# A change to a kernel

A Trainium2 kernel in Tile. Each change is traced through the code before it is run; then its result is given, and at the end why.

## The inputs

From the reference program:

~~~python
D_MODEL = 2048
BATCH = 1
SEQ = 256
DEPTH = 1
MEM_LEN = 256
RMS_EPS = 1e-6
MLSTM_HEADS = 4
MLSTM_WIDTH = D_MODEL // 2
MLSTM_V_DIM = MLSTM_WIDTH // MLSTM_HEADS
MLSTM_QK_DIM = MLSTM_V_DIM // 2
MLSTM_QK_WIDTH = MLSTM_HEADS * MLSTM_QK_DIM
MLSTM_CHUNK = 64
GATE_SOFTCAP = 15.0
RWKV_WIDTH = D_MODEL // 2
RWKV_HEAD = 64
RWKV_HEADS = RWKV_WIDTH // RWKV_HEAD
RWKV_DECAY_RANK = 64
RWKV_A_RANK = 64
RWKV_GATE_RANK = 160
RWKV_GN_EPS = 64e-5
MLSTM_COLS = (MLSTM_QK_WIDTH, MLSTM_QK_WIDTH, MLSTM_WIDTH, MLSTM_WIDTH, MLSTM_HEADS, MLSTM_HEADS)
RWKV_COLS = (RWKV_WIDTH, RWKV_WIDTH, RWKV_WIDTH, RWKV_DECAY_RANK, RWKV_A_RANK, RWKV_GATE_RANK)
MLSTM_TOTAL = sum(MLSTM_COLS)
RWKV_TOTAL = sum(RWKV_COLS)
GATE_TOTAL = 2 * D_MODEL
IN_COLS = MLSTM_TOTAL + RWKV_TOTAL + GATE_TOTAL
XATTN_HEADS = 4
XATTN_HEAD_DIM = 128
XATTN_WIDTH = XATTN_HEADS * XATTN_HEAD_DIM
D_FF = 4 * D_MODEL
CONV_WIDTH = 3
kernel_name = "hybrid_mlstm_rwkv7_gated_xattn_convffn"
~~~

The reference program's inputs, by name, type and shape:

~~~text
x: float32 [1, 256, 2048]
mem: float32 [1, 256, 2048]
mix_pre_norm: float32 [1, 2048]
w_in: float32 [1, 2048, 10536]
mlstm_b_i: float32 [1, 4]
mlstm_b_f: float32 [1, 4]
mlstm_head_norm: float32 [1, 1024]
rwkv_mu: float32 [1, 3360]
rwkv_w0: float32 [1, 1024]
rwkv_w_up: float32 [1, 64, 1024]
rwkv_a0: float32 [1, 1024]
rwkv_a_up: float32 [1, 64, 1024]
rwkv_g_up: float32 [1, 160, 1024]
rwkv_k_k: float32 [1, 1024]
rwkv_k_a: float32 [1, 1024]
rwkv_r_k: float32 [1, 16, 64]
rwkv_ln_g: float32 [1, 1024]
rwkv_ln_b: float32 [1, 1024]
w_branch_a: float32 [1, 1024, 2048]
w_branch_b: float32 [1, 1024, 2048]
w_mix_out: float32 [1, 2048, 2048]
mix_post_norm: float32 [1, 2048]
xattn_pre_norm: float32 [1, 2048]
mem_norm: float32 [1, 2048]
xattn_wq: float32 [1, 2048, 512]
xattn_wkv: float32 [1, 2048, 1024]
xattn_wo: float32 [1, 512, 2048]
xattn_post_norm: float32 [1, 2048]
ffn_pre_norm: float32 [1, 2048]
ffn_w_up: float32 [1, 2048, 16384]
ffn_conv_w: float32 [1, 3, 16384]
ffn_conv_b: float32 [1, 16384]
ffn_w_down: float32 [1, 8192, 2048]
ffn_post_norm: float32 [1, 2048]
~~~

## The kernel

This version passes the check below. Parts that the changes do not touch are left out, as marked.

~~~python
import math
from contextlib import ExitStack
import numpy as np
import concourse.bass as bass
import concourse.tile as tile
from concourse import mybir
F32 = mybir.dt.float32
F32R = mybir.dt.float32r
U8 = mybir.dt.uint8
AF = mybir.ActivationFunctionType
ALU = mybir.AluOpType
AX = mybir.AxisListType
P = 128
D = 2048
S = 256
KD = D // P
EPS = 1e-6
GN_EPS = 64e-5
CAP = 15.0
DECAY = -math.exp(-0.5)
DFF = 8192
_COLS = [
    ("mixg", 16), ("xg", 16), ("mg", 16), ("fg", 16), ("hn", 8), ("mu", 27),
    ("a0", 8), ("kk", 8), ("ka", 8), ("rk", 8), ("lng", 8), ("lnb", 8),
    ("postg", 16), ("xpostg", 16), ("fpostg", 16), ("bi", 1), ("bf", 1),
]
PC = {}
_o = 0
for _n, _w in _COLS:
    PC[_n] = _o
    _o += _w
NPAR = _o
_CC = [("id", 128), ("tri", 128), ("bones", 128), ("sm", 64), ("im", 64), ("bd", 64), ("caus", 128)]
CC = {}
_o = 0
for _n, _w in _CC:
    CC[_n] = _o
    _o += _w
NCON = _o
class Meter:
    def __init__(self, eng, fixed, per):
        self.eng, self.fixed, self.per, self.spent = eng, fixed, per, 0.0
    def __getattr__(self, name):
        f = getattr(self.eng, name)
        if name == "dma_start":
            return f
        def call(out, *a, **k):
            n = 1
            for w in out.shape[1:]:
                n *= w
            self.spent += self.fixed + self.per * n
            return f(out, *a, **k)
        return call
class Spread:
    RATE_D, RATE_A, CAP = 720.0, 820.0, 1400.0
    def __init__(self, act, dve):
        self.act, self.dve = act, dve
        self.bulk, self.back, self.chains = [], [], []
        self.cd = self.ca = 0.0
        self.tick = 0
    def _piece(self, s):
        d0, a0 = self.dve.spent, self.act.spent
        try:
            next(s["gen"])
        except StopIteration:
            s["done"] = True
        self.cd -= self.dve.spent - d0
        self.ca -= self.act.spent - a0
        if s["done"]:
            for l in (self.bulk, self.back, self.chains):
                if s in l:
                    l.remove(s)
    def add(self, gen, chain=0, phase=0, back=False):
        s = {"gen": gen, "done": False, "gap": chain, "next": self.tick + phase}
        (self.chains if chain else self.back if back else self.bulk).append(s)
        return s
    def half(self):
        self.tick += 1
        self.cd = min(self.cd + self.RATE_D, self.CAP)
        self.ca = min(self.ca + self.RATE_A, self.CAP)
        if (self.bulk or self.back) and self.cd > 0 and self.ca > 0:
            self._piece((self.bulk or self.back)[0])
        for s in list(self.chains):
            if self.tick >= s["next"] and self.cd > -700 and self.ca > -700:
                self._piece(s)
                s["next"] = self.tick + s["gap"]
    def need(self, s):
        while s and not s["done"]:
            if s in self.bulk:
                self._piece(self.bulk[0])
            elif s in self.back:
                self._piece(self.back[0])
            else:
                self._piece(s)
def layer(tc, d, dbg=None):
    with ExitStack() as ctx:
        ctx.enter_context(tc.manual_schedule())
        _layer(ctx, tc, tc.nc, d, dbg or (lambda n, t: None))
def _layer(ctx, tc, nc, d, dbg):
    act, dve = Meter(nc.scalar, 200.0, 0.83), Meter(nc.vector, 70.0, 1.04)
    pool, pe, sp = nc.gpsimd, nc.tensor, nc.sync
    side = Spread(act, dve)
    cp = ctx.enter_context(tc.tile_pool(name="cp", bufs=1))
    wp = ctx.enter_context(tc.tile_pool(name="wp", bufs=3))
    mp = ctx.enter_context(tc.tile_pool(name="mp", bufs=1))
    pp = ctx.enter_context(tc.tile_pool(name="pp", bufs=4, space=bass.MemoryType.PSUM))
    def U(name, shape=None, dt=F32):
        return mp.tile(shape or [P, 8, S], dt, tag="U", bufs=7, name=name)
    def T2(name, shape=None, dt=F32):
        return mp.tile(shape or [P, 2, S], dt, tag="T2", bufs=6, name=name)
    def EV(name, shape=None):
        return mp.tile(shape or [P, 2, S], F32, tag="ev", bufs=1, name=name)
    def big(name, shape=None, dt=F32):
        return mp.tile(shape or [P, KD, S], dt, tag="big", bufs=2, name=name)
    def hT(name):
        return mp.tile([P, KD, S], F32R, tag="hT", bufs=2, name=name)
    def C(name, tag, shape=None, dt=F32):
        return mp.tile(shape or [P, S], dt, tag=tag, bufs=1, name=name)
    def small(name, shape, bufs=2):
        return mp.tile(shape, F32, tag="sm_" + name, bufs=bufs, name=name)
    def acc(name, shape=None):
        return pp.tile(shape or [P, 512], F32, tag="acc", bufs=4, name=name)
    def aux(name, shape=None):
        return pp.tile(shape or [P, 512], F32, tag="aux", bufs=4, name=name)
    def mm(out, lhsT, rhs, start=True, stop=True):
        pe.matmul(out, lhsT, rhs, start=start, stop=stop, skip_group_check=True)
    x0 = [U("x0"), U("x1")]
    xq = [x0[c // 4][:, c % 4 * 2:c % 4 * 2 + 2] for c in range(8)]
    par = cp.tile([P, NPAR], F32, name="par")
    act.dma_start(par, d["par"])
    con = cp.tile([P, NCON], F32, name="con")
    act.dma_start(con, d["con"])
    up = U("up", [P, 2, 1024])
    gup = U("gup", [P, 2, 1024])
    act.dma_start(up[0:65, 0], d["w_up"])
    act.dma_start(up[64:128, 1], d["a_up"])
    act.dma_start(gup[:, 0], d["g_up"][0:128])
    act.dma_start(gup[0:32, 1], d["g_up"][128:160])
    lm = cp.tile([P, 2, 2, 64], U8, name="lm")
    def pcol(n, i=0, w=1):
        return par[:, PC[n] + i:PC[n] + i + w]
    def ccol(n, w, o=0):
        return con[:, CC[n] + o:CC[n] + o + w]
    ident = ccol("id", 128)
    mhalf = cp.tile([P, 16], F32, name="mhalf")
    pool.memset(mhalf, -0.5)
    act.activation(mhalf[:, 0:1], mhalf[:, 0:1], AF.Copy)
    ones = cp.tile([P, 1], F32, name="ones")
    pool.memset(ones, 1.0)
    om = cp.tile([P, 27], F32, name="om")
    oka = cp.tile([P, 8], F32, name="oka")
    def rstd_of(out, ss, n, eps=EPS):
        v = small("var", [P, 8])[:, 0:out.shape[1]]
        dve.tensor_scalar(v, ss, 1.0 / n, eps, op0=ALU.mult, op1=ALU.add)
        pool.tensor_tensor(out, v, mhalf[:, 0:out.shape[1]], op=ALU.pow)
    def split(hi, lo, src):
        act.copy(hi, src)
        dve.tensor_sub(lo, src, hi)
    def split_gain(hi, lo, src, g):
        act.activation(hi, src, AF.Identity, scale=g)
        dve.scalar_tensor_tensor(lo, src, g, hi, op0=ALU.mult, op1=ALU.subtract)
    def bc(ap, n):
        return ap.unsqueeze(1).broadcast_to((ap.shape[0], n, ap.shape[1]))
    class Stat:
        def __init__(self, name, tag=None):
            self.name, self.tag = name, tag or "ysb1"
            self.rc = cp.tile([P, 2], F32, name=name + "_c")
            self.rb = cp.tile([P, S], F32, tag="strb", bufs=2, name=name + "_b")
            self.n = 0
        def start(self):
            self.acc = C(self.name, self.tag, [P, 2, S])
        def add(self, src, eng=None):
            if self.n == 0:
                self.start()
                act.activation(self.acc, src, AF.Square)
            else:
                q = EV("sq")
                act.activation(q, src, AF.Square)
                (eng or dve).tensor_add(self.acc, self.acc, q)
            self.n += 1
        def finish(self, ps=None):
            ps = ps or aux
            q = ps("st", [P, 2])
            for t in range(2):
                for j in range(2):
                    mm(q[:, t:t + 1], self.acc[:, j, t * P:(t + 1) * P], ones, start=(j == 0), stop=(j == 1))
            rstd_of(self.rc, q, D)
            yield
            q = ps("stb", [P, S])
            for t in range(2):
                mm(q[:, t * P:(t + 1) * P], self.rc[:, t:t + 1].broadcast_to((P, P)), ident)
            dve.tensor_copy(self.rb, q)
            yield
    blocks = []
    def block(kind, srcs, xs, evac, before=None, cols=512, pool_=None, pre=None):
        blocks.append(dict(kind=kind, srcs=srcs, xs=xs, evac=evac, before=before, cols=cols,
                           pool=pool_ or acc, pre=pre, task=None))
        return blocks[-1]
    class Feed:
        def __init__(self):
            self.src = [s for b in blocks for s in b["srcs"]]
            self.raw, self.st, self.nd, self.ns, self.nl = {}, {}, 0, 0, 0
        def dma(self, upto):
            while self.nd <= min(upto, len(self.src) - 1):
                s = self.src[self.nd]
                r = wp.tile(list(s.shape), F32, tag="raw", bufs=3, name="raw")
                sp.dma_start(r, s)
                self.raw[self.nd] = r
                self.nd += 1
        def hi(self, upto):
            while self.ns <= min(upto, len(self.src) - 1):
                self.dma(self.ns)
                r = self.raw[self.ns]
                wh = wp.tile(list(r.shape), F32R, tag="wh", bufs=3, name="wh")
                nc.scalar.copy(wh, r)
                self.st[self.ns] = [wh, None]
                self.ns += 1
        def lo(self, upto):
            self.hi(upto)
            while self.nl <= min(upto, len(self.src) - 1):
                r = self.raw.pop(self.nl)
                wl = wp.tile(list(r.shape), F32R, tag="wl", bufs=3, name="wl")
                nc.vector.tensor_sub(wl, r, self.st[self.nl][0])
                self.st[self.nl][1] = wl
                self.nl += 1
    def run():
        feed = Feed()
        for c in range(8):
            sp.dma_start(xq[c], d["x"][:, c * 2:c * 2 + 2])
            feed.dma(min(c, 2))
        i = 0
        pend = []
        for b in blocks:
            if len(pend) >= 2:
                side.need(pend[-2])
            if b["before"]:
                b["before"]()
            nm = b["cols"] // P
            if b["kind"] == "fm":
                banks = [b["pool"]("fm", [P, 2, S]) for _ in range((nm + 1) // 2)]
            else:
                banks = [b["pool"]("tm") for _ in range(2)]
            nk = sum(s.shape[1] for s in b["srcs"])
            k = 0
            for ci, s in enumerate(b["srcs"]):
                if b["pre"]:
                    b["pre"](ci, feed)
                feed.lo(i + 1)
                feed.hi(i + 2)
                wh, wl = feed.st.pop(i)
                for kj in range(s.shape[1]):
                    xh, xl = b["xs"](k)
                    first, last = k == 0, k == nk - 1
                    if b["kind"] == "fm":
                        for m in range(nm):
# ... lines 256 to 260 left out
                            if nm == 8 and m == 3:
                                side.half()
                                feed.lo(i + 2)
                                feed.dma(i + 5)
# ... lines 265 to 270 left out
                    k += 1
                    side.half()
                    feed.lo(i + 2)
                    feed.dma(i + 5)
                i += 1
            b["task"] = side.add(b["evac"](banks))
            pend.append(b["task"])
    def W(name, blk):
        return [d[name][blk, c] for c in range(d[name].shape[1])]
# ... lines 280 to 282 left out
    def x_piece(c):
        for j in range(2):
            split_gain(hh[:, c * 2 + j], hl[:, c * 2 + j], xq[c][:, j], pcol("mixg", c * 2 + j))
        if c == 0:
            st0.start()
            pool.tensor_mul(st0.acc, xq[c], xq[c])
        else:
            q = EV("sq")
            pool.tensor_mul(q, xq[c], xq[c])
            pool.tensor_add(st0.acc, st0.acc, q)
    def pre_sm(ci, feed):
        if ci == 0:
            x_piece(0)
            feed.lo(0)
        if ci + 1 < 8:
            x_piece(ci + 1)
    def shiftmix(out, pr, mi, rows=slice(0, P)):
        dve.tensor_scalar(out[rows], pr[rows], om[rows, mi:mi + 1], None, op0=ALU.mult)
        dve.scalar_tensor_tensor(out[rows, 1:S], pr[rows, 0:S - 1], pcol("mu", mi)[rows], out[rows, 1:S],
                                 op0=ALU.mult, op1=ALU.add)
    M, tasks = {}, {}
    def sm_evac(ps):
        dve.tensor_scalar(om, pcol("mu", 0, 27), -1.0, 1.0, op0=ALU.mult, op1=ALU.add)
# ... lines 306 to 317 left out
        R = [T2("rows") for _ in range(4)]
        M["rows"] = R
        tasks["gates"] = side.add(gates(), chain=1)
        act.copy(R[0][0:4, 0], pr[32:36, 0])
        act.copy(R[0][0:4, 1], pr[64:68, 0])
# ... lines 323 to 334 left out
        at = U("at")
# ... lines 336 to 358 left out
    def lmask_load():
        lmf = C("lmf", "bkt0", [P, 2, 2, 64])
        act.dma_start(lmf, d["lm"])
        dve.tensor_copy(lm, lmf)
        yield
    cols = cp.tile([P, 8, 4], F32, name="cols")
    enm = cp.tile([P, 2, 4], F32, name="enm")
    CI = {(0, 0): 0, (0, 1): 1, (0, 2): 2, (0, 3): 3, (1, 2): 4, (1, 3): 5}
    def gates():
        RT = M["rows"]
        R = [RT[i // 2][0:4, i % 2] for i in range(8)]
        R4 = [r.rearrange("p (c t) -> p c t", c=4) for r in R]
        dve.tensor_scalar(R[0], R[0], pcol("bi")[0:4], None, op0=ALU.add)
        dve.tensor_scalar(R[1], R[1], pcol("bf")[0:4], None, op0=ALU.add)
        act.activation(RT[0][0:4], RT[0][0:4], AF.Tanh, scale=1.0 / CAP)
        yield
        act.activation(R[2], R[1], AF.Exp, scale=-CAP)
        dve.tensor_scalar(R[0], R[0], CAP, None, op0=ALU.mult)
        dve.tensor_scalar(R[3], R[2], 1.0, None, op0=ALU.add)
        act.activation(R[4], R[3], AF.Ln)
        dve.scalar_tensor_tensor(R[5], R[3], 1.0, R[2], op0=ALU.subtract, op1=ALU.subtract)
        yield
        dve.reciprocal(R[6], R[3])
        dve.tensor_mul(R[5], R[5], R[6])
        dve.scalar_tensor_tensor(R[4], R[4], -1.0, R[5], op0=ALU.mult, op1=ALU.add)
        yield
        src, alt = R4[4], R4[5]
        for s_ in (1, 2, 4, 8, 16, 32):
            dve.tensor_tensor(alt[:, :, s_:64], src[:, :, s_:64], src[:, :, 0:64 - s_], op=ALU.add)
            pool.tensor_copy(alt[:, :, 0:s_], src[:, :, 0:s_])
            src, alt = alt, src
            yield
        b4, fr = src, alt
        cl4 = R4[1]
        dve.tensor_sub(cl4, R4[0], b4)
        src, alt = R4[2], R4[3]
        pool.tensor_copy(src, cl4)
        yield
        for s_ in (1, 2, 4, 8, 16, 32):
            dve.tensor_tensor(alt[:, :, s_:64], src[:, :, s_:64], src[:, :, 0:64 - s_], op=ALU.max)
            pool.tensor_copy(alt[:, :, 0:s_], src[:, :, 0:s_])
            src, alt = alt, src
            yield
        cm4 = src
        g4, m4 = R4[6], R4[7]
        mpv = small("mpv", [4, 4], bufs=1)
        dve.tensor_scalar(g4[:, 0], cm4[:, 0], 0.0, None, op0=ALU.max)
        for c in range(1, 4):
            dve.tensor_add(mpv[:, c:c + 1], g4[:, c - 1, 63:64], b4[:, c - 1, 63:64])
            dve.tensor_scalar(g4[:, c], cm4[:, c], mpv[:, c:c + 1], None, op0=ALU.max)
            yield
        dve.tensor_add(m4, b4, g4)
        wsum = small("wsum", [4, 4, 4], bufs=1)
        bl = b4[:, :, 63]
        for c in range(3):
            pool.tensor_copy(wsum[:, c, c + 1:c + 2], bl[:, c:c + 1])
            for dq in range(c + 2, 4):
                dve.tensor_add(wsum[:, c, dq:dq + 1], wsum[:, c, dq - 1:dq], bl[:, dq - 1:dq])
        yield
        csr = {1: R4[2], 2: R4[3], 3: fr}
        for dq in (1, 2, 3):
            for c in range(4):
                if c < dq:
                    dve.tensor_scalar(csr[dq][:, c], cl4[:, c], wsum[:, c, dq:dq + 1], None, op0=ALU.add)
                elif c < 2 * (dq // 2) + 2:
                    pool.tensor_copy(csr[dq][:, c], cl4[:, c])
            yield
        fl = lambda v: v.rearrange("p c t -> p (c t)")
        q8 = aux("gcol", [P, 8, 4])
        for i, (v, h) in enumerate(((cl4, 0), (csr[1], 0), (csr[2], 0), (csr[3], 0), (csr[2], 1), (csr[3], 1),
                                    (m4, 0), (m4, 1))):
            pe.transpose(q8[:, i], fl(v)[:, h * P:(h + 1) * P], con[0:4, 0:4])
        dve.tensor_copy(cols, q8)
        act.activation(enm, cols[:, 6:8], AF.Exp, scale=-1.0)
        yield
        pw = U("pw", [P, 4, 384])
        M["pw"] = pw
        for h2 in range(2):
            q = aux("gbc", [P, 2, S])
            for j in range(2):
                mm(q[:, j], con[0:4, h2 * 2 + j:h2 * 2 + j + 1].broadcast_to((4, P)), R[6])
            for j in range(2):
                h = h2 * 2 + j
                for (jt, dq), ci in CI.items():
                    o = jt * 256 + dq * 64 - jt * 128
                    dve.tensor_scalar(pw[:, h, o:o + 64], q[:, j, dq * 64:(dq + 1) * 64], cols[:, ci, h:h + 1], 0.0,
                                      op0=ALU.subtract, op1=ALU.max)
                yield
        for h in range(4):
            act.activation(pw[:, h], pw[:, h], AF.Exp, scale=-1.0)
        cm = bc(ccol("caus", 128), 4)
        pool.tensor_mul(pw[:, :, 0:128], pw[:, :, 0:128], cm)
        pool.tensor_mul(pw[:, :, 256:384], pw[:, :, 256:384], cm)
        yield
    pce = cp.tile([P, 8, 4], F32, name="pce")
    def r_evac(hf):
        def gen(ps):
            if hf == 0:
                M["rr"] = U("rr")
            for g in range(2):
                pr = EV("pr")
                dve.tensor_mul(pr, ps[g], bc(st0.rb, 2))
                for j in range(2):
                    p = hf * 4 + g * 2 + j
                    shiftmix(M["rr"][:, p], pr[:, j], p)
                yield
        return gen
    def k_evac(hf):
        def gen(ps):
            if hf == 0:
                M["KR"] = big("KR", [P, 8, 4, 2, 64])
                M["BK"] = big("BK", [P, 8, 4, 2, 64])
            kr = M["BK"].rearrange("p a c s t -> p a (c s t)")
            for g in range(2):
                pr = EV("pr")
                dve.tensor_mul(pr, ps[g], bc(st0.rb, 2))
                for j in range(2):
                    p = hf * 4 + g * 2 + j
                    shiftmix(kr[:, p, 0:S], pr[:, j], 8 + p)
                yield
            for g in range(2):
                tasks["k"] = side.add(k_group(hf * 4 + g * 2), back=True)
            if hf == 1:
                side.add(inverses(), back=True)
        return gen
    def k_group(p0):
        KR, BK, at, lw, rr = M["KR"], M["BK"], M["at"], M["lw"], M["rr"]
        ss = slice(p0, p0 + 2)
        kt = U("kt", [P, 4, 2, S])
        k2, kk, nr, ep = (kt[:, i] for i in range(4))
        kr = BK.rearrange("p a c s t -> p a (c s t)")[:, ss, 0:S]
        f8 = lambda v: v.rearrange("p a (c t) -> p (a c) t", c=4)
        KR8, BK8 = (v[:, ss].rearrange("p a c s t -> p (a c) s t") for v in (KR, BK))
        for j in range(2):
            act.activation(kk[:, j], kr[:, j], AF.Identity, scale=pcol("kk", p0 + j))
        act.activation(nr, kk, AF.Square)
        yield
        q = aux("ssk", [P, 2, S])
        for j in range(2):
            mm(q[:, j], ccol("bones", 128), nr[:, j])
        dve.tensor_scalar(nr, q, 1e-24, None, op0=ALU.max)
        q = aux("cum", [P, 2, S])
        for j in range(2):
            for t in range(2):
                mm(q[:, j, t * P:(t + 1) * P], lw[:, t, (p0 + j) * P:(p0 + j + 1) * P], ccol("tri", 128))
        act.activation(ep, q, AF.Exp)
        yield
        act.activation(nr, nr, AF.Ln)
        act.activation(nr, nr, AF.Exp, scale=-0.5)
        yield
        for j in range(2):
            act.activation(k2[:, j], at[:, p0 + j], AF.Identity, scale=pcol("ka", p0 + j), bias=oka[:, p0 + j:p0 + j + 1])
        dve.tensor_mul(kk, kk, nr)
        pool.tensor_mul(KR8[:, :, 1], f8(rr[:, ss]), f8(ep))
        dve.scalar_tensor_tensor(KR8[:, :, 0, 1:64], f8(kk)[:, :, 1:64], -1.0, f8(ep)[:, :, 0:63],
                                 op0=ALU.mult, op1=ALU.mult)
        pool.tensor_scalar(KR8[:, :, 0, 0], f8(kk)[:, :, 0], -1.0, None, op0=ALU.mult)
        pool.tensor_copy(pce[:, ss], ep.rearrange("p a (c t) -> p a c t", c=4)[:, :, :, 63])
        pool.tensor_mul(k2, kr, k2)
        yield
        act.activation(nr, q, AF.Exp, scale=-1.0)
        dve.tensor_mul(kk, kk, at[:, ss])
        yield
        for e in range(2):
            dve.tensor_mul(BK8[E2[e], :, e], f8(kk)[E2[e]], f8(nr)[E2[e]])
            pool.tensor_mul(BK8[E2[e], :, 1 - e], f8(k2)[E2[e]], f8(nr)[E2[e]])
        yield
        for j in range(2):
            dve.scalar_tensor_tensor(rr[:, p0 + j], rr[:, p0 + j], pcol("rk", p0 + j), k2[:, j], op0=ALU.mult, op1=ALU.mult)
        yield
    def inverses():
        KR, BK = M["KR"], M["BK"]
        comp = C("comp", "ab0", [P, 16, 32])
        L = C("L", "uv0", [P, 16, 2, 16])
        Lf = L.rearrange("p c m i -> p (c m i)")
        pool.memset(L, 0.0)
        for m in range(2):
            pool.memset(Lf[:, m * 16:m * 16 + 15 * 33 + 1:33], 1.0)
        for hc in range(4):
            hf, c0 = hc // 2, hc % 2 * 2
            q = aux("gramA", [P, 2, 4, 64])
            for ci in range(2):
                for j in range(4):
                    for e in range(2):
                        p = hf * 4 + j
                        mm(q[E2[e], ci, j], KR[E2[e], p, c0 + ci, 0], BK[E2[e], p, c0 + ci, e])
            o = comp[:, :, hc * 8:hc * 8 + 8].rearrange("p s u -> p u s")
            for b in range(4):
                v = q.rearrange("p a j s -> p (a j) s")[:, :, b * 16:b * 16 + 16]
                mk = ccol("bd", 1, b * 16)
                if b == 0:
                    dve.tensor_scalar(o, v, mk, None, op0=ALU.mult)
                else:
                    dve.scalar_tensor_tensor(o, v, mk, o, op0=ALU.mult, op1=ALU.add)
            yield
        A = C("A", "ab1", [P, 16, 2, 16])
        flat3 = lambda v: v.rearrange("p a b -> p (a b)")
        flat4 = lambda v: v.rearrange("p a b c -> p (a b c)")
        dve.transpose(flat4(A), flat3(comp))
        tmp = C("tmp", "uv1", [P, 2, 16, 16])
        for i in range(1, 16):
            a = A[:, 0:i, :, i].rearrange("p j m -> p m j").unsqueeze(2).broadcast_to((P, 2, i, i))
            lv = L.rearrange("p c m i -> p m c i")
            dve.tensor_tensor(tmp[:, :, 0:i, 0:i], a, lv[:, :, 0:i, 0:i], op=ALU.mult)
            dve.tensor_reduce(lv[:, :, 0:i, i], tmp[:, :, 0:i, 0:i], axis=AX.X, op=ALU.add)
            if i % 2 == 0 or i > 8:
                yield
        Lt = C("Lt", "ab0", [P, 16, 2, 16])
        act.copy(Lt, L.rearrange("p c m i -> p i m c"))
        M["CM"], M["CT"] = T2("CM", [P, 16, 32]), T2("CT", [P, 16, 32])
        dve.transpose(flat3(M["CM"]), flat4(L))
        dve.transpose(flat3(M["CT"]), flat4(Lt))
        M["inv"] = True
        start_rwkv()
        yield
    def start_rwkv():
        for hf in range(2):
            if M.get("inv") and ("v", hf) in M and hf not in tasks:
                tasks[hf] = side.add(rwkv(hf), chain=2, phase=hf)
    def v_evac(hf):
        def gen(ps):
            if hf == 0:
                M["vT"] = U("vT")
            for g in range(2):
                p0 = hf * 4 + g * 2
                pr = EV("pr")
                dve.tensor_mul(pr, ps[g], bc(st0.rb, 2))
                for j in range(2):
                    shiftmix(M["vT"][:, p0 + j], pr[:, j], 16 + p0 + j)
                yield
            M["v", hf] = True
            start_rwkv()
            tasks["bon", hf] = side.add(bonus(hf), back=True)
        return gen
    def bonus(hf):
        if hf == 0:
            M["bv"] = U("bv")
        for g in range(2):
            p0 = hf * 4 + g * 2
            q = aux("bon", [P, 2, S])
            for j in range(2):
                mm(q[:, j], ccol("bones", 128), M["rr"][:, p0 + j])
            dve.tensor_mul(M["bv"][:, p0:p0 + 2], q, M["vT"][:, p0:p0 + 2])
            yield
    E2 = [slice(0, 64), slice(64, 128)]
    T = [cp.tile([P, 4, 64], F32, name=f"T{hf}") for hf in range(2)]
    def rwkv(hf):
        KR, BK, vT, gT = M["KR"], M["BK"], M["vT"], M["gT"]
        sm, im = ccol("sm", 64), ccol("im", 64)
        p0 = hf * 4
        flat = lambda ap: ap.rearrange("p a t -> p (a t)")
        bd = bc(ccol("bd", 64), 4).rearrange("p j (b s) -> p j b s", b=4)
        def lmask(l, k):
            return bc(lm[:, l, k], 4)
        def heads():
            for j in range(4):
                for e in range(2):
                    yield j, e
        ysb = None
        for c in range(4):
            if c % 2 == 0:
                ysb = C(f"ysb{hf}", f"ysb{hf}", [P, 8, 64])
            q = aux("bkt", [P, 4, 128])
            for j in range(4):
                pe.transpose(q[:, j], flat(BK[:, p0 + j, c]), ident)
            bkt = C("bkt", f"bkt{hf}", [P, 4, 128])
            act.copy(bkt, q)
            gr = C("gr", f"gr{hf}", [P, 2, 4, 64])
            ab = C("ab", f"ab{hf}", [P, 2, 4, 64])
            for e in range(2):
                q = aux("gram", [P, 4, 128])
                for j in range(4):
                    mm(q[:, j], flat(BK[E2[e], p0 + j, c]), flat(KR[E2[e], p0 + j, c]))
                dve.tensor_mul(ab[:, e], q[:, :, 0:64], bc(sm, 4))
                dve.tensor_mul(gr[:, e], q[:, :, 64:128], bc(im, 4))
                yield
            m, mt = C("m", f"m{hf}", [P, 4, 64]), C("mt", f"mt{hf}", [P, 4, 64])
            u0 = hf * 16 + c * 4
            for o, src in ((m, M["CM"]), (mt, M["CT"])):
                v = src[:, :, u0:u0 + 4].rearrange("p s j -> p j s").unsqueeze(2).broadcast_to((P, 4, 4, 16))
                dve.tensor_mul(o.rearrange("p j (b s) -> p j b s", b=4), v, bd)
            uv = C("uv", f"uv{hf}", [P, 2, 4, 64])
            q = aux("vwin", [P, 4, 64])
            for j, e in heads():
                mm(q[E2[1 - e], j], vT[E2[e], p0 + j, c * 64:(c + 1) * 64], con[E2[e], e * 64:e * 64 + 64])
            for e in range(2):
                act.copy(uv[E2[1 - e], e], q[E2[1 - e]])
            yield
            xs_ = C("xs", f"xs{hf}", [P, 4, 64])
            for l in range(2):
                q = aux("lv1", [P, 4, 64])
                for j, e in heads():
                    mm(q[E2[e], j], ab[E2[e], e, j], m[E2[e], j])
                t1 = C("t1", f"t1{hf}", [P, 4, 64])
                act.copy(t1, q)
                if l == 0:
                    q = aux("X", [P, 4, 64])
                    for j, e in heads():
                        mm(q[E2[e], j], ab[E2[1 - e], e, j], uv[E2[1 - e], e, j])
                    act.copy(xs_, q)
                elif c:
                    q = aux("X0", [P, 4, 64])
                    for j, e in heads():
                        mm(q[E2[e], j], KR[E2[e], p0 + j, c, 0], T[hf][E2[e], j])
                    dve.tensor_add(xs_, xs_, q)
                yield
                q = aux("lv2", [P, 2, 4, 64])
                for j, e in heads():
                    if l == 0:
                        mm(q[E2[e], 0, j], mt[E2[e], j], t1[E2[e], j])
                    mm(q[E2[e], 1, j], t1[E2[e], j], mt[E2[e], j])
                if l == 0:
                    dve.copy_predicated(m, lmask(l, 0), q[:, 0])
                dve.copy_predicated(mt, lmask(l, 1), q[:, 1])
                yield
            q = aux("U", [P, 4, 64])
            for j, e in heads():
                mm(q[E2[e], j], mt[E2[e], j], xs_[E2[e], j])
            act.copy(uv[E2[0], 0], q[E2[0]])
            dve.tensor_copy(uv[E2[1], 1], q[E2[1]])
            yield
            if c < 3:
                q2 = aux("Tn", [P, 4, 64])
                for j, e in heads():
                    mm(q2[E2[e], j], bkt[:, j, e * 64:e * 64 + 64], uv[:, e, j])
            cr = E2[c % 2]
            ye = ysb.rearrange("p (a b) v -> p b a v", b=2)
            for e in range(2):
                q = aux("Y", [P, 4, 64])
                for j in range(4):
                    if c:
                        mm(q[cr, j], KR[E2[e], p0 + j, c, 1], T[hf][E2[e], j], stop=False)
                    mm(q[cr, j], gr[:, e, j], uv[:, e, j], start=(c == 0))
                act.copy(ye[cr, e], q[cr])
            if c < 3:
                pcb = pce[:, p0:p0 + 4, c].unsqueeze(2).broadcast_to((P, 4, 64))
                if c:
                    dve.tensor_add(T[hf], T[hf], q2)
                    dve.tensor_mul(T[hf], T[hf], pcb)
                else:
                    dve.tensor_mul(T[hf], q2, pcb)
            yield
            if c % 2 == 0:
                continue
            if c == 1:
                side.need(tasks["bon", hf])
                bv = M["bv"]
            tt = c // 2
            y = ysb
            mean = small("gm", [P, 8])
            dve.tensor_reduce(mean, y, axis=AX.X, op=ALU.add)
            dve.tensor_scalar(mean, mean, -1.0 / 64, None, op0=ALU.mult)
            dve.tensor_add(y, y, mean.unsqueeze(2).broadcast_to((P, 8, 64)))
            yield
            sq = C("gsq", f"bkt{hf}", [P, 8, 64])
            act.activation(sq, y, AF.Square)
            var = small("gv", [P, 8])
            dve.tensor_reduce(var, sq, axis=AX.X, op=ALU.add)
            r = small("gr", [P, 8])
            rstd_of(r, var, 64, GN_EPS)
            yield
            dve.tensor_mul(y, y, r.unsqueeze(2).broadcast_to((P, 8, 64)))
            yield
            q = aux("yT", [P, 4, 128])
            for j in range(4):
                pe.transpose(q[:, j], y[:, j * 2:j * 2 + 2].rearrange("p a b -> p (a b)"), ident)
            z = C("z", f"gr{hf}", [P, 4, 128])
            for j in range(4):
                act.activation(z[:, j], q[:, j], AF.Identity, scale=pcol("lng", p0 + j), bias=pcol("lnb", p0 + j))
            yield
            bvs = bv[:, p0:p0 + 4, tt * P:(tt + 1) * P]
            dve.tensor_add(bvs, bvs, z)
            dve.tensor_mul(bvs, bvs, gT[:, p0:p0 + 4, tt * P:(tt + 1) * P])
            yield
        M["r", hf] = True
        if ("r", 1 - hf) in M:
            tasks["hb"] = side.add(hb_split(), back=True)
    def q_evac(i):
        def gen(ps):
            if i == 0:
                side.need(tasks["k"])
                M["qk"] = U("qk")
            qk = M["qk"]
            for g in range(2):
                o = qk[:, i * 4 + g * 2:i * 4 + g * 2 + 2]
                if i == 0:
                    dve.tensor_mul(o, ps[g], bc(st0.rb, 2))
                else:
                    dve.scalar_tensor_tensor(o, ps[g], 128 ** -0.5, bc(st0.rb, 2), op0=ALU.mult, op1=ALU.mult)
                yield
            if i == 1:
                for h in range(4):
                    q = aux("sc", [P, 384])
                    for jt in range(2):
                        mm(q[:, jt * 256:jt * 256 + 256 - jt * 128], qk[:, 4 + h, jt * 128:(jt + 1) * 128],
                           qk[:, h, jt * 128:256])
                    dve.tensor_mul(M["pw"][:, h], M["pw"][:, h], q)
                    yield
        return gen
    def vm_evac(n):
        def gen(ps):
            if n == 0:
                M["vm"] = U("vm", [P, 2, 1024])
            for t in range(2):
                act.activation(M["vm"][:, t, n * 512:(n + 1) * 512], ps[t], AF.Copy, scale=st0.rc[:, t:t + 1])
            yield
        return gen
    def o_evac(n):
        def gen(ps):
            if n == 0:
                M["so"] = U("so", [P, 2, 1024])
            for t in range(2):
                act.activation(M["so"][:, t, n * 512:(n + 1) * 512], ps[t], AF.Sigmoid, scale=st0.rc[:, t:t + 1])
            yield
            if n == 1:
                yield from mlstm()
        return gen
    def mlstm():
        pw, vm, so = M["pw"], M["vm"], M["so"]
# ... lines 778 to 822 left out
    def hb_split():
        side.need(o1["task"])
        hb = [U(f"hb{i}", dt=F32R) for i in range(2)]
        M["hb"] = hb
        for p2 in range(4):
            s2 = slice(p2 * 2, p2 * 2 + 2)
            split(hb[0][:, s2], hb[1][:, s2], M["bv"][:, s2])
            yield
    def gate_evac(i, cb):
        def gen(ps):
            sg = [T2("sg") for _ in range(2)]
            M["sg", i, cb] = sg
            for g in range(2):
                dve.tensor_mul(sg[g], ps[g], bc(st0.rb, 2))
                act.activation(sg[g], sg[g], AF.Sigmoid)
                yield
        return gen
    def br_evac(i, cb):
        def gen(ps):
            sg = M["sg", i, cb]
            if cb == 0 and i == 0:
                M["pa"] = [U("pa0"), U("pa1")]
            if cb == 0 and i == 1:
                M["mg"] = [big("mgh", dt=F32R), big("mgl", dt=F32R)]
            for g in range(2):
                s2 = slice(cb * 4 + g * 2, cb * 4 + g * 2 + 2)
                pa = M["pa"][cb // 2][:, (cb % 2) * 4 + g * 2:(cb % 2) * 4 + g * 2 + 2]
                if i == 0:
                    dve.tensor_mul(pa, ps[g], sg[g])
                else:
                    dve.tensor_mul(sg[g], ps[g], sg[g])
                    dve.tensor_add(sg[g], sg[g], pa)
                    split(M["mg"][0][:, s2], M["mg"][1][:, s2], sg[g])
                yield
        return gen
    def y_evac(b, st, key, gname):
        def gen(ps):
            if b == 0:
                M[key] = [U("z0"), U("z1")]
            z = M[key][b // 2]
            for g in range(2):
                st.add(ps[g])
                for j in range(2):
                    m = (b % 2) * 4 + g * 2 + j
                    act.activation(z[:, m], ps[g][:, j], AF.Copy, scale=pcol(gname, b * 4 + g * 2 + j))
                yield
        return gen
# ... lines 870 to 872 left out
        def part(v, k2):
            return v[k2 // 4][:, (k2 % 4) * 2:(k2 % 4) * 2 + 2]
# ... lines 875 to 893 left out
    for hf in range(2):
        block("fm", W("w_in", hf), xs0, r_evac(hf))
    for hf in range(2):
        block("fm", W("w_in", 2 + hf), xs0, k_evac(hf))
    for hf in range(2):
        block("fm", W("w_in", 4 + hf), xs0, v_evac(hf))
    def drain_bulk():
        while side.bulk:
            side._piece(side.bulk[0])
    block("fm", W("w_in", 6), xs0, q_evac(0))
    block("fm", W("w_in", 7), xs0, q_evac(1), before=lambda: [side.need(tasks[n]) for n in ("gates", ("bon", 0), ("bon", 1))])
    for n in range(2):
        block("tm", W("w_in", 8 + n), xs0, vm_evac(n))
    for n in range(2):
        o1 = block("tm", W("w_in", 10 + n), xs0, o_evac(n))
    def need_hb():
        for hf in range(2):
            side.need(tasks[hf])
        side.need(tasks["hb"])
    sty = Stat("sty")
    stm = Stat("stm", "ysb0")
# ... lines 915 to 929 left out
    def start_mem():
        tasks["mem"] = side.add(mem_prep(), chain=4)
    def gated(i, cb, before):
        xs = lambda k: (M[("ha", "hb")[i]][0][:, k], M[("ha", "hb")[i]][1][:, k])
        return block("fm", W("w_br", i * 4 + cb), xs, br_evac(i, cb), before=before)
    NF = 2
    for i in range(2):
        for cb in range(4 + NF):
            if cb < 4:
                block("fm", W("w_in", 12 + i * 4 + cb), xs0, gate_evac(i, cb))
            if cb >= NF:
                before = None
                if cb == NF:
                    before = need_hb if i else lambda: side.need(o1["task"])
                elif i and cb == 4:
                    before = start_mem
                br = gated(i, cb - NF, before)
    def load_x():
        M["xr"] = [U("xr0"), U("xr1")]
        for i in range(2):
            sp.dma_start(M["xr"][i], d["x"][:, i * 8:i * 8 + 8])
    def mo_xs(k):
        if k == 12:
            side.need(br["task"])
        return M["mg"][0][:, k], M["mg"][1][:, k]
    for b in range(4):
# ... lines 956 to 959 left out
    def start_res1():
        side.need(tasks["mem"])
        drain_bulk()
        M["qh"] = big("qh", dt=F32R), big("ql", dt=F32R)
        side.add(residual(sty, "z1", stx, M["qh"][0], M["qh"][1], "xg", nc.gpsimd))
    def kx_evac(ps):
        M["kT"] = [T2("kT") for _ in range(2)]
        for g in range(2):
            dve.tensor_mul(M["kT"][g], ps[g], bc(stm.rb, 2))
        yield
    def qx_evac(ps):
        M["qT"] = [T2("qT") for _ in range(2)]
        for g in range(2):
            dve.tensor_mul(M["qT"][g], ps[g], bc(stx.rb, 2))
            yield
        yield from softmax()
    def vx_evac(ps):
        M["xv"] = [C("xv", f"bkt{t}", [P, 512]) for t in range(2)]
        for t in range(2):
            act.activation(M["xv"][t], ps[t], AF.Copy, scale=stm.rc[:, t:t + 1])
        yield
# ... lines 981 to 1007 left out
    def xo():
        M["oT"] = U("oT", [P, 2, 4, S], F32R)
        for h2 in range(2):
            q = aux("xo", [P, 2, S])
            for j in range(2):
                h = h2 * 2 + j
                for mt in range(2):
                    mm(q[:, j], M["xv"][mt][:, h * P:(h + 1) * P], M["pT"][h][:, mt], start=(mt == 0), stop=(mt == 1))
            split(M["oT"][:, 0, h2 * 2:h2 * 2 + 2], M["oT"][:, 1, h2 * 2:h2 * 2 + 2], q)
            yield
# ... lines 1018 to 1021 left out
    def need_o():
        drain_bulk()
        s = side.add(xo())
        side.need(s)
    for b in range(4):
        block("fm", W("w_xo", b), lambda k: (M["oT"][:, 0, k], M["oT"][:, 1, k]), y_evac(b, st3, "z2", "xpostg"),
              before=need_o if b == 0 else None)
    stf = Stat("stf")
    def start_ffn():
        M["cv"] = C("cv", "ysb0", [P, 4, P])
        act.dma_start(M["cv"], d["conv"])
        drain_bulk()
        M["fh"], M["fl"] = hT("fh"), hT("fl")
        r = residual(st3, "z2", stf, M["fh"], M["fl"], "fg", nc.gpsimd)
        for _ in range(12):
            next(r)
        side.add(r)
    M["ac"] = []
    def actile(k):
        while len(M["ac"]) <= (k // 16 if k < 32 else 2 + (k - 32) // 8):
            n = len(M["ac"])
            M["ac"].append(big("ac") if n < 2 else U("ac"))
        return M["ac"][k // 16][:, k % 16] if k < 32 else M["ac"][2 + (k - 32) // 8][:, (k - 32) % 8]
    def fu_evac(b):
        def gen(ps):
            us = [C("us", f"gr{g}", [P, 2, S]) for g in range(2)]
            tt = [[C("tg", f"m{j}") for j in range(2)], [C("tu", f"mt{j}") for j in range(2)]]
            cv = M["cv"]
            def base(i):
                for j in range(2):
                    f = i * 64 + b * 2 + j
                    act.activation(tt[i][j], us[i][:, j], AF.Identity, scale=cv[:, 2, f:f + 1], bias=cv[:, 3, f:f + 1])
            def taps(i):
                for j in range(2):
                    f = i * 64 + b * 2 + j
                    o, u = tt[i][j], us[i][:, j]
                    dve.scalar_tensor_tensor(o[:, 1:S], u[:, 0:S - 1], cv[:, 1, f:f + 1], o[:, 1:S],
                                             op0=ALU.mult, op1=ALU.add)
                    dve.scalar_tensor_tensor(o[:, 2:S], u[:, 0:S - 2], cv[:, 0, f:f + 1], o[:, 2:S],
                                             op0=ALU.mult, op1=ALU.add)
            dve.tensor_mul(us[0], ps[0], bc(stf.rb, 2))
            yield
            base(0)
            dve.tensor_mul(us[1], ps[1], bc(stf.rb, 2))
            yield
            base(1)
            taps(0)
            yield
            for j in range(2):
                act.activation(tt[0][j], tt[0][j], AF.Gelu_apprx_tanh)
            taps(1)
            yield
            for j in range(2):
                dve.tensor_mul(actile(b * 2 + j), tt[0][j], tt[1][j])
            yield
# ... lines 1077 to 1081 left out
    AT = ["ab0", "ab1", "uv0", "uv1"]
    M["as"] = {}
    def asplit(k):
        if k not in M["as"]:
            n = k // 2
            a = C("ah", AT[n % 2], [P, 2, S], F32R)
            b_ = C("al", AT[2 + n % 2], [P, 2, S], F32R)
            for j in range(2):
                split(a[:, j], b_[:, j], actile((k + j) % 64))
                M["as"][k + j] = (a[:, j], b_[:, j])
        return M["as"][k]
    def ax(n):
        def xs(k):
            kk = n * 64 + k
            if k % 2 == 0:
                asplit(kk)
                if kk + 2 < 128 and (k < 62 or n == 0):
                    asplit(kk + 2)
            return M["as"].pop(kk)
        return xs
    def fd_evac0(ps):
        M["z3"] = U("z3")
        for g in range(4):
            sto.add(ps[g])
            for j in range(2):
                act.activation(M["z3"][:, g * 2 + j], ps[g][:, j], AF.Copy, scale=pcol("fpostg", g * 2 + j))
            yield
# ... lines 1109 to 1131 left out
def _blocks(w, cols):
    k, n = w.shape
    kp = 1024 // cols
    return np.ascontiguousarray(w.reshape(k // (P * kp), kp, P, n // cols, cols).transpose(3, 0, 2, 1, 4))
def _ptile(v):
    return np.ascontiguousarray(v.reshape(-1, P).T)
# ... lines 1138 to 1141 left out
    same = (i[:, None] // 64) == (i[None] // 64)
# ... lines 1143 to 1164 left out
    def put(n, v, rows=P):
        par[:rows, PC[n]:PC[n] + v.shape[1]] = v
# ... lines 1167 to 1206 left out
def kernel(**inputs):
# ... lines 1208 to 1211 left out
    d = {k[3:-5]: nc.dram_tensor(k, v.shape, mybir.dt.from_np(v.dtype), kind="ExternalInput").ap()
         for k, v in arrays.items()}
    d["out"] = nc.dram_tensor("out_0_dram", (P, KD, S), F32, kind="ExternalOutput").ap()
# ... lines 1215 to 1220 left out
~~~

## The check

Each version is built for the chip and then run in the instruction-level simulator with its race detector on. The run must end, and the outputs must be finite and agree with the reference within bounds. A version can fail by a data race, a semaphore race, a deadlock, NaN or inf, wrong values, a read of memory that it has not written, or a refusal by the build. The simulator fills memory that was never written with NaN and refuses most reads of bytes that still belong to an earlier tile. Tile gives a tile its slot at its first write; tiles of one tag take their slots in the order in which the code first writes them, while other ready work may be reordered; a deadlock over slots is found when the kernel is built.

## Change 1, to the kernel above

~~~diff
--- before.py
+++ after.py
@@ -52,7 +52,7 @@
             return f(out, *a, **k)
         return call
 class Spread:
-    RATE_D, RATE_A, CAP = 720.0, 820.0, 1400.0
+    RATE_D, RATE_A, CAP = 600.0, 820.0, 700.0
     def __init__(self, act, dve):
         self.act, self.dve = act, dve
         self.bulk, self.back, self.chains = [], [], []
@@ -574,7 +574,7 @@
     def start_rwkv():
         for hf in range(2):
             if M.get("inv") and ("v", hf) in M and hf not in tasks:
-                tasks[hf] = side.add(rwkv(hf), chain=2, phase=hf)
+                tasks[hf] = side.add(rwkv(hf), chain=3, phase=hf)
     def v_evac(hf):
         def gen(ps):
             if hf == 0:
~~~

### Trace

1. The diff, hunk by hunk.
 - `RATE_D` goes from 720 to 600 and `CAP` from 1400 to 700. Both set how many side pieces `half()` emits. No tile, bank, semaphore or shape is named.
 - `rwkv(hf)` gets `chain=3` instead of 2. Its pieces are emitted later relative to the block evacuations. This touches the lifetimes of tags "T2" (`CM`, `CT`), "U" (`vT`, `gT`, `bv`), "big" (`KR`, `BK`) and the per-`hf` C tags.

2. Could a data or semaphore race arise? The kernel writes no increments or waits; Tile generates them from tile accesses. Moving emission changes order, not that coverage. The arithmetic inside each piece is untouched, so wrong values have no source here. Closed.

3. Does reordering read a name before its writer? `q_evac(0)` opens with `side.need(tasks["k"])`. The second q block has `before=lambda: [side.need(tasks[n]) for n in ("gates", ("bon", 0), ("bon", 1))]`. `side.back` is FIFO: k groups, `inverses`, bonuses. Needing `("bon", 1)` therefore finishes `inverses`, so `start_rwkv` has run by the start of block q1. `need_hb` finishes both rwkv tasks and `hb_split` before the first i=1 branch block. Names are covered.

4. The remaining risk is slots. `manual_schedule` suggests that emission order stands, so a tile whose slot is freed only by later work on the same engine can never be written.
 - U (7 slots): at branch 0 the printed users are `gT`, `vT`, `bv`, `pa0`, `pa1`, plus `ha`. If `ha` is a pair of U tiles that makes seven, which fits even with rwkv unfinished. The allocations of `gT` and `ha`, and the body of `mlstm`, are left out.
 - big (2 slots): `KR` and `BK` give way to `mg` only in `br_evac(1, 0)`, after `need_hb`. Closed.
 - "ysb0" and "ysb1": `Stat("sty")` and `Stat("stm", "ysb0")` start after `need_hb`. Closed.

5. T2 has 6 slots. The four `rows` tiles are used by `gates`, finished before q1. `CM` and `CT` live until both chains read them at c=3, in `for o, src in ((m, M["CM"]), (mt, M["CT"]))`. Each gate evac takes two: `sg = [T2("sg") for _ in range(2)]`. With NF=2 the order is g0, g1, g2, br0. `br_evac(0, 0)` is the first reader that releases sg0, and it is queued behind g2's evac in `bulk`. So g2's evac wants six sg slots. If `CM` and `CT` are live, eight are wanted of six.

6. Is `CM` dead by then? Pieces per rwkv: 9 for an even c and 14 for an odd c. The third piece of c=3 is number 9+14+9+3 = 35. At gap 2 it comes 68 halves after the start; at gap 3 it comes 102, plus one of phase for hf=1. A w_in block with 512 columns has 16 halves. From the start of q1, the blocks q1, two vm, two o, g0, g1, g2 give 128 halves before g2's evac can begin. The old slack of about 60 halves falls to about 25.

7. Do the budgets eat that slack? Chains stop while `cd <= -700`. From k1 to q0, DVE demand is about 17k (k groups), 10k (`inverses`) and 12k (evacs): 39k in about 60 halves. At 600 that supply is about 36k; at 720 it was 43k. So `inverses` probably ends by force at q1, along with 2.4k of bonuses. This leaves several thousand of debt, about 9 stalled halves.
 `need(pend[-2])` then forces `mlstm` before g1. Its cost is not printed; a few thousand forced costs about 8 more. Since `s["next"] = self.tick + s["gap"]`, each stall shifts every later piece.

8. Correction to step 7: stalls are not all additive, since a stall under the 3-tick gap is absorbed. The last read then falls near half 115 to 130, against 128. Nothing in `gate_evac` or the g2 block needs `tasks[hf]`; the only rwkv wait is in `need_hb`, far later. No printed line closes this.

9. If the last read is late, g2's `dve.tensor_mul(sg[g], ps[g], bc(st0.rb, 2))` waits for a slot. That slot is freed by rwkv's `dve.tensor_mul` emitted behind it on the same DVE queue. The hidden `mlstm` may also take T2 or U tiles while `CM`, `CT` and `vT` remain live, where the faster chain had nearly released them.

10. Weighing: races, values and unwritten reads close. The one exposed fault is a slot cycle on T2, possible rather than proved, since the tick count is close and `mlstm` is unseen. The forecast leans to a deadlock found at build, with a pass not far behind.

Verdict before the run: it deadlocks (chance of passing: 43 in 100).

### Result

The version deadlocked.

~~~text
DeadlockException: Deadlock detected!
Tile sg_5273 (needed by I-5275, InstTensorTensor from kernel.py::52) is waiting for a slot of tag 'T2' of pool 'mp' (bufs=6); all of that tag's slots are held by CM_2618, CT_2619, sg_4558, sg_4559, sg_4850, sg_4851.
Tile raw_5295 (needed by I-5296, InstDMACopy from kernel.py::207) is waiting for a slot of tag 'raw' (without tag= or offset=, a tile's tag is its name) of pool 'wp' (bufs=3); all of that tag's slots are held by raw_5131, raw_5171, raw_5243.
Tile Y_5330 (needed by I-5331, InstMatmult from kernel.py::126) is waiting for a slot of tag 'aux' of pool 'pp' (bufs=4); all of that tag's slots are held by Tn_5311, Y_5320, bkt_5277, gram_5286.
If the tiles on a line above must be live at the same time, raise bufs= for their tag or give some of them another tag.
  line 1215, in kernel: with tile.TileContext(nc) as tc:
~~~

## Trying a fix

Step 5 found this: `sg_5273` needs one of T2's six slots, held by `CM_2618`, `CT_2619` and four `sg` tiles. `chain=3` left `rwkv` unfinished at g2's evacuation. Both chains must finish before g2, as `need_hb` demands only later; this keeps the new pacing.

~~~diff
--- before.py
+++ after.py
@@ -937,5 +937,6 @@
         for cb in range(4 + NF):
             if cb < 4:
-                block("fm", W("w_in", 12 + i * 4 + cb), xs0, gate_evac(i, cb))
+                rw = (lambda: [side.need(tasks[hf]) for hf in range(2)]) if i == 0 and cb == NF else None
+                block("fm", W("w_in", 12 + i * 4 + cb), xs0, gate_evac(i, cb), before=rw)
             if cb >= NF:
                 before = None
~~~

All reads of `CM` and `CT` are now emitted before g2's evacuation, so its two `sg` tiles join four others in six slots. `hb_split` may run sooner: `hb0`, `hb1`, `bv`, `pa0`, `pa1` and a likely pair for `ha` make seven U tiles, which fit. The forced pieces leave a large debt in `cd`, so later pieces shift, and the left-out `mem_prep` could expose another slot cycle. A pass is likely. Chance of passing: 84 in 100.

The patched version passed the check.

The run confirms that forcing both chains before g2 ends the build's deadlock and exposes no second one; the patched version was not run on a chip. The patch cures the fault but orders more than needed. "Both chains must finish before g2" is false: only their c=3 reads of `CM` and `CT` must precede g2's `sg` writes. The overlap of their remaining pieces with g2 is given up. The try also blames `chain=3` alone: by the trace's count that gap puts the last read at half 102 or 103, before 128, so stalled halves were needed too. The pair for `ha` and `mem_prep` were guesses.

## Why change 1 failed

The rule that a tile takes its slot at its first write is in the stated check. With `manual_schedule` keeping the emission order, a slot must therefore not depend on a release emitted later on the writer's own queue. Before the change, timing alone kept the two reads ahead of the third gate evacuation: with `chain=2` the 35th piece came 68 halves after the start at the earliest. No wait tied that evacuation to `CM` and `CT`. The patch supplies one.

On a chip. The build stops while the instructions are being ordered, so no program exists and nothing reaches a chip.

The trace in hindsight. The forecast was right. Step 5 decided it, with step 9 giving the order on the DVE queue. Recounted, 35 pieces, 68 and 102 halves, and 128 halves before g2's evacuation all hold.

Step 8's "The last read then falls near half 115 to 130" is false: Tn_5311 comes after g2's evacuation starts, about half 129, with c below 3. That chain's c=3 read is at least three pieces, nine halves, later: about 138 or more. Its reason is also too broad: by `s["next"] = self.tick + s["gap"]` a stall under three ticks is absorbed only where it falls between due ticks, and one that covers a due tick shifts every later piece.

Step 7's cost figures were estimates and rested partly on the unseen `mlstm`; its 9 and 8 stalled halves are too few, since going from 102 to about 138 takes some 36. Step 9's doubt about `mlstm` holding T2 is settled: the holders are only `CM`, `CT` and four `sg`. Step 4's U count rested on left-out lines, and the message names no U tile. The patched version keeps `chain=3` and the lower rates, so the new pacing did not have to be taken back, though the pieces still left at g2 are forced together.

To carry over. When a change slows a paced side chain in a manually scheduled Tile kernel, count for each tag the chain's long-lived tiles plus the tiles that the main blocks can hold at the same time before the chain's last read. If the sum exceeds `bufs`, look for an explicit wait that forces the last read first, since pacing alone supplies only a margin.
